# A change to a kernel

A Trainium2 kernel in raw Bass. Each change is traced through the code before it is run; then its result is given, and at the end why.

## The inputs

From the reference program:

~~~python
D_MODEL = 1024
BATCH = 1
SEQ = 256
DEPTH = 2
DEC_BATCH = 8
DEC_SEQ = 1
PAST_LEN = 2048
PAGE_SIZE = 128
POOL_WIDTH = D_MODEL // 2
POOL_WINDOWS = (2, 4, 8, 16)
N_POOL_GROUPS = len(POOL_WINDOWS)
POOL_GROUP = POOL_WIDTH // N_POOL_GROUPS
POOL_STATE = max(POOL_WINDOWS) - 1
SSM_WIDTH = D_MODEL // 2
SSM_GROUP = 16
N_SSM_GROUPS = SSM_WIDTH // SSM_GROUP
SSM_STATE = 64
DT_MIN = 1e-3
DT_MAX = 1e-1
IN_WIDTH = POOL_WIDTH + SSM_WIDTH + 2 * D_MODEL
D_FF = 11 * D_MODEL // 4
N_EXPERTS = 8
TOP_K = 2
D_FF_EXPERT = 7 * D_MODEL // 2
N_DENSE = (DEPTH + 1) // 2
N_MOE = DEPTH // 2
ALPHA = (2.0 * DEPTH) ** 0.25
BETA = (8.0 * DEPTH) ** -0.25
LN_EPS = 1e-5
kernel_name = "hybrid_pool_s5_deepnorm_moe_step"
~~~

The reference program's inputs, by name, type and shape:

~~~text
x_prompt: float32 [1, 256, 1024]
x_sample: float32 [8, 1, 1024]
state_pool: float32 [2, 8, 15, 512]
state_ssm_re: float32 [2, 8, 32, 64]
state_ssm_im: float32 [2, 8, 32, 64]
ln1_g: float32 [2, 1024]
ln1_b: float32 [2, 1024]
w_in: float32 [2, 1024, 3072]
b_in: float32 [2, 3072]
w_pool: float32 [2, 4, 128, 128]
pool_scale: float32 [2, 512]
lambda_re: float32 [2, 32, 64]
lambda_im: float32 [2, 32, 64]
log_dt: float32 [2, 32]
b_re: float32 [2, 32, 64, 16]
b_im: float32 [2, 32, 64, 16]
c_re: float32 [2, 32, 16, 64]
c_im: float32 [2, 32, 16, 64]
d_skip: float32 [2, 32, 16]
w_glu: float32 [2, 512, 512]
b_glu: float32 [2, 512]
w_proj_a: float32 [2, 512, 1024]
w_proj_b: float32 [2, 512, 1024]
w_out: float32 [2, 1024, 1024]
ln2_g: float32 [2, 1024]
ln2_b: float32 [2, 1024]
w_ffn_gate: float32 [1, 1024, 2816]
w_ffn_up: float32 [1, 1024, 2816]
w_ffn_down: float32 [1, 2816, 1024]
w_router: float32 [1, 1024, 8]
b_router: float32 [1, 8]
w_moe_gate: float32 [1, 8, 1024, 3584]
w_moe_up: float32 [1, 8, 1024, 3584]
w_moe_down: float32 [1, 8, 3584, 1024]
~~~

## The kernel

This version passes the check below. Parts that the changes do not touch are left out, as marked.

~~~python
import math
from contextlib import ExitStack
import concourse.bass as bass
from concourse import mybir
F32 = mybir.dt.float32
F32R = mybir.dt.float32r
I32 = mybir.dt.int32
ALU = mybir.AluOpType
ACT = mybir.ActivationFunctionType
AX = mybir.AxisListType
P = 128
D = 1024
KD = D // P
SEQ = 256
NDEC = 8
T = SEQ + NDEC
TILES = ((0, P), (P, P), (2 * P, NDEC))
# ... lines 18 to 32 left out
NFT = FF // P
NE = 8
FE = 7 * D // 2
FCH = 512
NFC = FE // FCH
# ... lines 38 to 45 left out
NBANK = 8
MAXPASS = 3 * NE
C_BIN, C_LN1G, C_LN1B, C_LN2G, C_LN2B, C_PS, C_BG, C_END = 0, 48, 64, 80, 88, 96, 104, 112
def weight_plan(w):
# ... lines 50 to 52 left out
    for l in range(DEPTH):
        win = w["w_in"][l]
        for key, at in [(("ub", l), PW), (("ua", l), 0)] + [(("gate", l, n), PW + SW + 512 * n) for n in range(4)]:
# ... lines 56 to 65 left out
        if l == 0:
# ... lines 67 to 69 left out
            for m in range(4):
                for a in range(0, NFT, 8):
                    b = min(a + 8, NFT)
                    add(("down", m, a), w["w_ffn_down"][0][P * a:P * b, 256 * m:256 * m + 256], b - a, 256)
    return plan
PASS_SLOTS = []
for _f in range(NFC + 1):
    if _f < NFC:
        PASS_SLOTS += [("gate", _f, 0), ("gate", _f, 1), ("up", _f, 0), ("up", _f, 1)]
    if _f > 0:
# ... lines 80 to 86 stand in the diff
    for l in range(DEPTH):
        tiles += [(("ub", l, h), "d") for h in range(3)] + [(("ua", l, m), "a") for m in range(4)]
        if l == 0:
            tiles += [(("ct", l, r), "d") for r in range(2)]
        tiles += [(("ut", l, i), "a") for i in range(3)] + [(("pd", l), "d")]
        tiles += [(("gate", l, m), "a") for m in range(16)]
        tiles += [(("h0", l, r), "a") for r in range(2)] + [(("rows", l, s), "a") for s in range(2)]
        if l == 0:
            tiles += s5_matrices(l)
        tiles += [(("chunk", l, r), "d") for r in range(3)] + [(("mix", l, g), "a") for g in range(4)]
        tiles += [(("pa", l, m), "d") for m in range(KD)]
        tiles += [(("y", l, i), "ad"[i % 2]) for i in range(NG // 4)]
        tiles += [(("yt", l, k), "a") for k in range(4)] + [(("ytd", l), "a"), (("state", l), "a"), (("stated", l), "a")]
        tiles += [(("glu", l, m), "a") for m in range(4)]
        tiles += [(("pb", l, m), "d") for m in range(KD)] + [(("out", l, m), "d") for m in range(KD)]
        tiles += [(("mean", l, 0), "d"), (("var", l, 0), "d")]
        if l == 0:
            for f in range(NFT):
                tiles += [(("fg", f), "a"), (("fu", f), "d")]
                if f == 3:
                    tiles += [(("ct", 1, r), "d") for r in range(2)]
            tiles += s5_matrices(1)
            tiles += [(("down", m), "d") for m in range(KD)] + [(("mean", l, 1), "d"), (("var", l, 1), "d")]
    tiles += [(("logit",), "d")] + [(("xtok", i), "a") for i in range(6)] + [(("pos",), "d")]
    tiles += [(("gather0", 0), "d"), (("gather0", 1), "d")]
    return tiles
class Tiles:
    def __init__(self, tiles):
        self.keys = [k for k, _ in tiles]
        self.filled = {k: i + 1 for i, (k, _) in enumerate(tiles)}
        count = {"a": 0, "d": 0}
        self.emptied = {}
        for k, owner in tiles:
            count[owner] += 1
            self.emptied[k] = (owner, count[owner])
        self.count = count
        self.bank = {k: i % NBANK for i, k in enumerate(self.keys)}
PASS_TILES = [(("scatter", _s), "d", (7, 6, 4, 5)[_s % 4]) for _s in range(6)]
for _f in range(NFC):
# ... lines 126 to 133 stand in the diff
    n_plan = len(plan)
    slot_of = {key: i for i, (key, _, _, _) in enumerate(plan)}
    tiles = Tiles(psum_plan())
    per_pass = Tiles([(k, owner) for k, owner, _ in PASS_TILES])
    pass_bank = {k: b for k, _, b in PASS_TILES}
    assert PER_PASS % RING == 0
    with ExitStack() as ctx:
        def sb(name, shape, dt=F32):
            return ctx.enter_context(nc.sbuf_tensor(name, shape, dt))
        def sem(name):
            return ctx.enter_context(nc.semaphore(name))
# ... lines 145 to 156 left out
        ident = sb("ident", [P, P])
# ... lines 158 to 175 left out
        with ExitStack() as early:
            def sb_early(name, shape):
                return early.enter_context(nc.sbuf_tensor(name, shape, F32))
# ... lines 179 to 188 left out
            xT = sb_early("xT", [P, KD, T])
# ... lines 190 to 195 left out
        hidT_hi = [sb(f"hidT_hi{i}", [P, 4, P], F32R) for i in range(2)]
        hidT_lo = [sb(f"hidT_lo{i}", [P, 4, P], F32R) for i in range(2)]
        rT = r_all[:, 0:KD * T].rearrange("p (k t) -> p k t", k=KD)
        wide_t = wide[:, :].rearrange("p (k t) -> p k t", k=25)
        gates = wide_t[:, 0:16, :]
        mT = wide_t[:, 16:24, :]
        hT = wide_t[:, 0:NFT, :]
        prod = r_all[:, 0:prod_size]
        xstage = wide[:, 0:3 * D].rearrange("p (h n) -> p h n", h=3)
# ... lines 205 to 239 left out
        y_e = ssm[:, 10240:11264]
        pick = block3(11264, 3, P)
        pickg = block3(11648, 3, P)
        spread = ssm[:, 12032:12032 + T]
# ... lines 244 to 252 left out
        prm = r_all[0:96, 0:P]
# ... lines 254 to 258 left out
        bank = [ctx.enter_context(nc.psum_tensor(f"bank{i}", [P, 512], F32)) for i in range(NBANK)]
        landed = [sem(f"weights_landed{i}") for i in range(RING)]
        used = sem("weights_used")
        filled = sem("tiles_filled")
        emptied = {"a": sem("tiles_emptied_by_act"), "d": sem("tiles_emptied_by_dve")}
        x_in, prm_in, layer_in, router_in, lnb_in, stored = map(
            sem, ("x_in", "params_in", "layer_in", "router_in", "lnb_in", "stored"))
# ... lines 266 to 274 left out
        centred, squared, std_ready, norm_ready, x_next = map(
            sem, ("centred", "squared", "std_ready", "norm_ready", "x_next"))
# ... lines 277 to 283 left out
        def tile_in(eng, key):
            eng.wait_ge(filled, tiles.filled[key])
            return bank[tiles.bank[key]]
# ... lines 287 to 289 left out
        def pass_tile_in(eng, key, i):
            eng.wait_ge(filled, i * len(per_pass.keys) + (len(tiles.keys) + per_pass.filled[key]))
            return bank[pass_bank[key]]
        def wait_pass_emptied(eng, key, i, back=0):
            owner, n = per_pass.emptied[key]
            eng.wait_ge(emptied[owner],
                        i * per_pass.count[owner] + (tiles.count[owner] + n - back * per_pass.count[owner]))
# ... lines 297 to 306 left out
        def _(sp):
            for jj in range(CHUNK):
                h, at = jj // 4, 32 * (jj % 4)
                sp.dma_start(xstage[at:at + 32, h, :],
                             w["x_prompt"][0].rearrange("(c j) n -> j c n", j=CHUNK)[jj]).then_inc(x_in, 16)
            sp.dma_start(xstage[0:NDEC, 2, :], w["x_sample"].rearrange("b o n -> (b o) n")).then_inc(x_in, 16)
# ... lines 313 to 331 left out
            npass = sp.value_load(npass_i[0:1, 0:1], min_val=NE, max_val=MAXPASS)
# ... lines 333 to 337 left out
        def _(pool):
# ... lines 339 to 380 left out
            for l in range(DEPTH):
# ... lines 382 to 393 left out
                for r, (one, dec) in enumerate(((re_p, re_s), (im_p, im_s))):
# ... lines 395 to 400 left out
            for i, name in enumerate(("ln2_g", "ln2_b")):
                pool.dma_start(lnb[:, i, :], w[name][DEPTH - 1].partition_broadcast(P)).then_inc(lnb_in, 16)
            for h, (_, m) in enumerate(TILES):
# ... lines 404 to 416 left out
        def _(act):
            def load_layer(l):
                for r, (b, c, s) in enumerate((("b_re", "c_re", "state_ssm_re"), ("b_im", "c_im", "state_ssm_im"))):
# ... lines 420 to 427 left out
            act.dma_start(prm[0:32, :], w["lambda_re"].rearrange("l (q h) p -> (l q) (h p)", h=2)).then_inc(prm_in, 16)
            act.dma_start(prm[32:64, :], w["lambda_im"].rearrange("l (q h) p -> (l q) (h p)", h=2)).then_inc(prm_in, 16)
            act.dma_start(dtrow[64:96, :], w["log_dt"].rearrange("l (q h) -> (l q) h", h=2)).then_inc(prm_in, 16)
            for at, name, n in ((C_BIN, "b_in", 48), (C_LN1G, "ln1_g", 16), (C_LN1B, "ln1_b", 16), (C_LN2G, "ln2_g", 8),
                                (C_LN2B, "ln2_b", 8), (C_PS, "pool_scale", 8), (C_BG, "b_glu", 8)):
                src = w[name].rearrange("l n -> (l n)").rearrange("(r n) -> r n", n=P)[0:n, :]
                act.dma_start(cols[at:at + n, :], src).then_inc(prm_in, 16)
            act.dma_start(dsk[:, :], w["d_skip"].rearrange("l g c -> (l g) c")).then_inc(prm_in, 16)
# ... lines 436 to 441 stand in the diff
            act.activation(tiny[:, 2, :], tiny[:, 1, :], ACT.Exp).then_inc(exp_ready, 1)
            act.wait_ge(trig_arg, 1)
# ... lines 444 to 451 stand in the diff
                        act.activation(w1T[r][:, 4 * i:4 * i + 4, :],
                                       tile_in(act, ("w1t", l, r, i))[:, :].rearrange("p (q n) -> p q n", q=4),
                                       ACT.Copy).then_inc(emptied["a"], 1)
            def mixer(l):
                act.wait_ge(prm_ready, 3)
                for m in range(4):
                    ps = tile_in(act, ("ua", l, m))
                    bias = colT[:, C_BIN + 24 * l + m:C_BIN + 24 * l + m + 1]
                    act.activation(udec[:, m, :], ps[:, SEQ:T], ACT.Identity, bias=bias).then_inc(udec_ready, 1)
# ... lines 461 to 463 left out
                for i in range(3):
                    a, b = 12 * i, min(12 * i + 12, NG)
                    act.activation(ucol[:, a:b, :],
                                   tile_in(act, ("ut", l, i))[:, 0:(b - a) * UC].rearrange("p (g c) -> p g c", c=UC),
                                   ACT.Copy).then_inc(emptied["a"], 1)
                for m in range(16):
                    act.activation(gates[:, m, :], tile_in(act, ("gate", l, m))[:, 0:T], ACT.Tanh, scale=0.5,
                                   bias=colH[:, C_BIN + 24 * l + 8 + m:C_BIN + 24 * l + 9 + m]).then_inc(emptied["a"], 1)
                for r in range(2):
                    act.activation(sprev[r][:, :, NCH:UC],
                                   tile_in(act, ("h0", l, r))[:, 0:P].rearrange("p (b q) -> p q b", q=NQ),
                                   ACT.Copy).then_inc(emptied["a"], 1)
                for s in range(2):
                    n = (PSTATE, NDEC)[s]
                    act.activation(rows[s], tile_in(act, ("rows", l, s))[0:n, :], ACT.Copy).then_inc(emptied["a"], 1)
                if l == 0:
                    transposed_w1(l)
                for g in range(4):
                    act.activation(oaT[:, g, :], tile_in(act, ("mix", l, g))[:, 0:T], ACT.Copy,
                                   scale=colD[:, 4 * l + g:4 * l + g + 1]).then_inc(emptied["a"], 1)
                for i in range(0, NG // 4, 2):
                    to = ytok.rearrange("p j (q h) c -> p h j q c", h=2)[0:UC, 0, :, 2 * i:2 * i + 4, :]
                    act.activation(to,
                                   tile_in(act, ("y", l, i))[0:UC, :].rearrange("p (g j c) -> p j g c", g=4, j=CHUNK),
                                   ACT.Copy).then_inc(emptied["a"], 1)
                for k in range(4):
                    ps = tile_in(act, ("yt", l, k))
                    act.activation(yT[:, k, 0:SEQ], ps[:, 0:SEQ], ACT.Copy, scale=0.5)
                    act.activation(gel[:, k, 0:SEQ], ps[:, 0:SEQ], ACT.Square).then_inc(emptied["a"], 1)
                ps = tile_in(act, ("ytd", l))[:, 0:4 * NDEC].rearrange("p (k b) -> p k b", k=4)
                act.activation(yT[:, :, SEQ:T], ps, ACT.Copy, scale=0.5)
                act.activation(gel[:, :, SEQ:T], ps, ACT.Square).then_inc(emptied["a"], 1)
                if l == 1:
                    act.wait_ge(states_out, 16 * 4)
                act.activation(srow_p[:, :, :], tile_in(act, ("state", l))[0:NQ, 0:2 * P]
                               .rearrange("p (r n) -> p r n", r=2), ACT.Copy).then_inc(emptied["a"], 1)
                act.activation(srow[:, :, :], tile_in(act, ("stated", l))[:, 0:2 * P]
                               .rearrange("p (r n) -> p r n", r=2), ACT.Copy).then_inc(emptied["a"], 1)
# ... lines 502 to 504 left out
                        .then_inc(gelu_tanh, 1)
                act.wait_ge(y_ready, 4 * l + 4)
                for m in range(4):
                    act.activation(gel[:, m, :], tile_in(act, ("glu", l, m))[:, 0:T], ACT.Tanh, scale=0.5,
# ... lines 509 to 520 stand in the diff
                for k in range(KD):
                    act.wait_ge(norm_ready, KD * n + k + 1)
                    act.activation(xT[:, k, :], rT[:, k, :], ACT.Identity, bias=colT[:, at + k:at + k + 1])\
                        .then_inc(x_next, 1)
            def dense_ffn():
                act.wait_ge(rows_out, 16 * 2)
                load_layer(1)
                for f in range(NFT):
                    if f >= 2:
                        wait_emptied(act, ("fu", f - 2))
                    act.activation(silu_f[:, f % 2, :], tile_in(act, ("fg", f))[:, 0:T], ACT.Silu)\
# ... lines 532 to 539 left out
            for i in range(6):
                h, half = i // 2, i % 2
                m = TILES[h][1]
                act.activation(xtok[0:m, h, 512 * half:512 * half + 512], tile_in(act, ("xtok", i))[0:m, :], ACT.Copy)\
# ... lines 544 to 546 left out
            def gathered_hi(ps, n):
                act.activation(xg_hi[:, 4 * n:4 * n + 4, :], ps[:, :].rearrange("p (k s) -> p k s", k=4), ACT.Copy)\
                    .then_inc(xg_hi_ready, 1)
            act.wait_ge(rows_out, 16 * 2 * DEPTH)
            for n in range(2):
                gathered_hi(tile_in(act, ("gather0", n)), n)
            def one_pass(i):
                def weights_hi(s):
                    ring_slot = landed_slot(act, s, i)
                    act.wait_ge(used, i * PER_PASS + (n_plan + s - PAIRS + 1))
                    act.activation(w_hi[s % PAIRS][:, :], ring_slot[:, :], ACT.Copy).then_inc(w_hi_ready, 1)
                def hidden_hi(f):
                    g = (f - 2) % NFC
                    act.wait_ge(used, i * PER_PASS + (n_plan + PASS_SLOTS.index(("down", g, 1)) + 1
                                                      - (PER_PASS if f < 2 else 0)))
                    act.activation(hidT_hi[f % 2][:, :, :], pass_tile_in(act, ("hT", f), i)[:, :]
                                   .rearrange("p (f s) -> p f s", f=4), ACT.Copy).then_inc(hidT_hi_ready, 1)
                for s, (what, f, h) in enumerate(PASS_SLOTS):
# ... lines 565 to 568 left out
                    if (what, h) == ("gate", 1):
                        wait_pass_emptied(act, ("u", (f - 2) % NFC), i, back=int(f < 2))
                        act.activation(silu_e[f % 2], pass_tile_in(act, ("g", f), i)[:, :], ACT.Silu)\
                            .then_inc(emptied["a"], 1)
                        if f == 0:
                            act.activation(spread, pass_tile_in(act, ("spread",), i)[:, 0:T], ACT.Copy)\
                                .then_inc(emptied["a"], 1)
# ... lines 576 to 585 stand in the diff
            act.activation(small3[11], small3[10], ACT.Sqrt).then_inc(fstd_ready, 1)
        @block.vector
        def _(dve):
            n_step = 0
            def step(ins):
# ... lines 591 to 594 left out
            def tt(out, a, b, op):
                return dve.tensor_tensor(out, a, b, op)
            def complex_mul(out, a, b, t):
                tt(t[0], a[0], b[0], ALU.mult)
                step(tt(t[1], a[1], b[1], ALU.mult))
                step(tt(out[0], t[0], t[1], ALU.subtract))
                tt(t[0], a[0], b[1], ALU.mult)
                step(tt(t[1], a[1], b[0], ALU.mult))
                step(tt(out[1], t[0], t[1], ALU.add))
            (DT, ARE, MOD, AIM, RED, ABS, SIN, COS, LBR, LBI, FR, FI, UR, UI, MOD8, T0, T1, T2) = (
                tiny[:, i, :] for i in range(18))
            lre, lim = prmT[:, 0:32], prmT[:, 32:64]
# ... lines 607 to 620 stand in the diff
                step(tt(AIM, lim, DT, ALU.mult))
                step(dve.tensor_scalar(T0, AIM, 1.0 / (2.0 * math.pi), MAGIC, ALU.mult, ALU.add))
                step(dve.tensor_scalar(T0, T0, MAGIC, None, ALU.subtract))
                last = AIM
                for c in TWO_PI:
# ... lines 626 to 644 left out
                step(dve.tensor_scalar(T1, LBR, 1.0, None, ALU.subtract))
# ... lines 646 to 651 left out
                step(tt(FI, FI, T2, ALU.subtract))
                step(tt(FI, FI, T0, ALU.mult))
            def s5_tables(l):
# ... lines 655 to 657 left out
                def wide_pair(p, n):
                    return tuple(x.to_broadcast([P, NQ, n]) for x in p)
                def work_pair(n):
                    return tuple(scr[:, r, 0:NQ * n].rearrange("p (q n) -> p q n", q=NQ) for r in range(2))
                for tab, first in ((powr, (LBR, LBI)), (turn, (UR, UI))):
                    dve.memset(tab[:, 0, :, 0:1], 1.0)
                    dve.memset(tab[:, 1, :, 0:1], 0.0)
                    dve.tensor_copy(tab[:, 0, :, 1:2], first[0][:, L].unsqueeze(2))
                    step(dve.tensor_copy(tab[:, 1, :, 1:2], first[1][:, L].unsqueeze(2)))
# ... lines 667 to 706 left out
            def s5_outputs(l):
                c_wait = tiles.emptied[("ct", l, 1)][1]
# ... lines 709 to 742 left out
            def pooling(l):
# ... lines 744 to 758 left out
                for g, wd in enumerate(WINDOWS):
                    def steps(v, n):
# ... lines 761 to 772 left out
            def states(l):
                L = slice(NQ * l, NQ * l + NQ)
                er, ei = turn[:, 0, :, :], turn[:, 1, :, :]
                ar, ai, dec = (tile_in(dve, ("chunk", l, r)) for r in range(3))
# ... lines 777 to 783 left out
                step(tt(turned[1], turned[1], mixed[1], ALU.subtract))
# ... lines 785 to 789 left out
                for r, op in enumerate((ALU.subtract, ALU.add)):
# ... lines 791 to 794 left out
                    step(tt(sfin[:, r, :].unsqueeze(2), turned[0][:, :, NCH - 1:NCH], turned[1][:, :, NCH - 1:NCH], op))
                wait_emptied(dve, ("h0", l, 1))
                h0 = [sprev[r][:, :, NCH:UC] for r in range(2)]
                lam = [x[:, L].unsqueeze(2).to_broadcast([P, NQ, NDEC]) for x in (LBR, LBI)]
                t = [scr[:, r, 0:NQ * NDEC].rearrange("p (q b) -> p q b", q=NQ) for r in range(2)]
                dec = dec[:, 0:2 * NQ * NDEC].rearrange("p (r q b) -> p r q b", r=2, q=NQ)
                for r, op in enumerate((ALU.subtract, ALU.add)):
# ... lines 802 to 818 left out
            def residual(key, factor):
                for m in range(KD):
                    dve.scalar_tensor_tensor(out=rT[:, m, :], in0=tile_in(dve, (*key, m))[:, 0:T], scalar=factor,
                                             in1=xT[:, m, :], op0=ALU.mult, op1=ALU.add).then_inc(emptied["d"], 1)
            def rsqrt(y, std, v, t):
                step(tt(t, y, y, ALU.mult))
                step(tt(t, t, v, ALU.mult))
                step(dve.tensor_scalar(t, t, -0.5, 1.5, ALU.mult, ALU.add))
# ... lines 827 to 836 stand in the diff
                dve.tensor_scalar(std4[:, 1, :], var, EPS, None, ALU.add).then_inc(emptied["d"], 1)
                wait_emptied(dve, ("var", l, which))
                rsqrt(std4[:, 2, :], None, std4[:, 1, :], std4[:, 3, :])
                at = (C_LN1G + KD * l) if which == 0 else C_LN2G
                for k in range(KD):
                    dve.scalar_tensor_tensor(out=rT[:, k, :], in0=rT[:, k, :], scalar=colT[:, at + k:at + k + 1],
                                             in1=std4[:, 2, :], op0=ALU.mult, op1=ALU.mult).then_inc(norm_ready, 1)
            def mixer(l):
# ... lines 845 to 853 left out
                for m in range(KD):
                    wait_emptied(dve, ("gate", l, m))
                    dve.scalar_tensor_tensor(out=mT[:, m, :], in0=gates[:, m, :], scalar=1.0,
                                             in1=tile_in(dve, ("pa", l, m))[:, 0:T], op0=ALU.add, op1=ALU.mult)\
                        .then_inc(emptied["d"], 1)
                for i in range(1, NG // 4, 2):
                    to = ytok.rearrange("p j (q h) c -> p h j q c", h=2)[0:UC, 1, :, 2 * (i - 1):2 * (i - 1) + 4, :]
                    dve.tensor_copy(to,
                                    tile_in(dve, ("y", l, i))[0:UC, :].rearrange("p (g j c) -> p j g c", g=4, j=CHUNK))\
# ... lines 863 to 868 left out
                for m in range(KD):
                    wait_emptied(dve, ("gate", l, 8 + m))
                    dve.scalar_tensor_tensor(out=gates[:, 8 + m, :], in0=gates[:, 8 + m, :], scalar=1.0,
                                             in1=tile_in(dve, ("pb", l, m))[:, 0:T], op0=ALU.add, op1=ALU.mult)\
                        .then_inc(emptied["d"], 1)
                    wait_emptied(dve, ("pb", l, m))
                    tt(mT[:, m, :], mT[:, m, :], gates[:, 8 + m, :], ALU.add).then_inc(m_ready, 1)
                residual(("out", l), 0.25 / ALPHA)
                layer_norm(l, 0)
            def dense_ffn():
                for f in range(NFT):
                    wait_emptied(dve, ("fg", f))
                    tt(hT[:, f, :], silu_f[:, f % 2, :], tile_in(dve, ("fu", f))[:, 0:T], ALU.mult)\
# ... lines 882 to 893 left out
            def routing():
# ... lines 895 to 904 left out
                tt(LG[:, 0:2, :], ps[:, 0:2 * NE].rearrange("p (h e) -> p h e", e=NE),
                   brt[:, :].unsqueeze(1).to_broadcast([P, 2, NE]), ALU.add)
                tt(LG[0:NDEC, 2, :], ps[0:NDEC, 2 * NE:3 * NE], brt[0:NDEC, :], ALU.add).then_inc(emptied["d"], 1)
                wait_emptied(dve, ("logit",))
                for m, one in ((M1, BEST), (M2, SECOND)):
# ... lines 910 to 914 left out
                    if one is BEST:
                        step(dve.scalar_tensor_tensor(out=LG, in0=BEST, scalar=-3.0e38, in1=LG, op0=ALU.mult, op1=ALU.add))
                tt(SEL, BEST, SECOND, ALU.add).then_inc(sel_ready, 1)
                tt(DIFF, M2, M1, ALU.subtract).then_inc(rexp_arg, 1)
# ... lines 919 to 925 left out
                for i in range(6):
                    h, half = i // 2, i % 2
                    m = TILES[h][1]
                    wait_emptied(dve, ("xtok", i))
                    dve.tensor_copy(acc[0:m, h, 512 * half:512 * half + 512], xtok[0:m, h, 512 * half:512 * half + 512])
                ps = tile_in(dve, ("pos",))
# ... lines 932 to 949 left out
            def slots(out, weight, i, ready):
                for h, (_, m) in enumerate(TILES):
                    ins = dve.tensor_scalar(out[0:m, h, :], iota[0:m, :], pos_of[0:m, h, bass.ds(i, 1)],
                                            weight[0:m, h, bass.ds(i, 1)], ALU.is_equal, ALU.mult)
                ins.then_inc(ready, 1)
            def gathered_lo(ps, n, count):
                dve.wait_ge(xg_hi_ready, count)
                at = slice(4 * n, 4 * n + 4)
                tt(xg_lo[:, at, :], ps[:, :].rearrange("p (k s) -> p k s", k=4), xg_hi[:, at, :], ALU.subtract)\
# ... lines 959 to 965 stand in the diff
            def one_pass(i):
                def hidden_lo(f):
                    dve.wait_ge(hidT_hi_ready, i * NFC + (f + 1))
                    tt(hidT_lo[f % 2][:, :, :], pass_tile_in(dve, ("hT", f), i)[:, :]
                       .rearrange("p (f s) -> p f s", f=4), hidT_hi[f % 2][:, :, :], ALU.subtract)\
                        .then_inc(emptied["d"], 1)
                for s in range(PER_PASS):
                    dve.wait_ge(w_hi_ready, i * PER_PASS + (s + 1))
                    tt(w_lo[s % PAIRS][:, :], ring[(n_plan + s) % RING][:, :], w_hi[s % PAIRS][:, :], ALU.subtract)\
# ... lines 975 to 977 left out
                    if s == 1:
                        wait_pass_emptied(dve, ("spread",), i, back=1)
# ... lines 980 to 985 left out
                    if (what, h) == ("up", 1):
                        wait_pass_emptied(dve, ("g", f), i)
                        wait_pass_emptied(dve, ("hT", (f - 2) % NFC), i, back=int(f < 2))
                        tt(hid_e[f % 2], silu_e[f % 2], pass_tile_in(dve, ("u", f), i)[:, :], ALU.mult)\
                            .then_inc(emptied["d"], 1)
# ... lines 991 to 1000 stand in the diff
                step(dve.memset(mv, 1.0))
                for h, (_, m) in enumerate(TILES):
                    for half in range(2):
                        ins = dve.bn_stats(stats[0:m, h, 6 * half:6 * half + 6], acc[0:m, h, 512 * half:512 * half + 512])
# ... lines 1005 to 1011 left out
                for h, (_, m) in enumerate(TILES):
                    row = acc[0:m, h, :]
                    step(dve.tensor_scalar(row, row, mv[0:m, h, 0:1], Y[0:m, h:h + 1], ALU.subtract, ALU.mult))
# ... lines 1015 to 1023 left out
            dve.memset(spread, 0.0)
            dve.memset(y_e, 0.0).then_inc(scatter_zero, 1)
            for n in range(2):
                gathered_lo(tile_in(dve, ("gather0", n)), n, n + 1)
            dve.wait_ge(npass_ready, 1)
            npass = dve.value_load(npass_i[0:1, 0:1], min_val=NE, max_val=MAXPASS)
            with dve.Fori(0, npass) as i:
                one_pass(i)
            scattered(npass, range(6))
            final_norm(npass * per_pass.count["d"] + (tiles.count["d"] + 6))
        @block.tensor
        def _(pe):
            owed = [0]
            def mm(out, lhsT, rhs, start, stop, signal=None):
                ins = pe.matmul(out, lhsT, rhs, start=start, stop=stop, skip_group_check=True)
                if signal is not None:
                    ins.then_inc(signal, 1)
                elif owed[0]:
                    ins.then_inc(used, 1)
                    owed[0] = 0
                return ins
            def turn_over(out, in_, n, signal=None, at=0):
                ins = pe.transpose(out, in_, ident[at:at + n, at:at + n])
                if signal is not None:
                    ins.then_inc(signal, 1)
                elif owed[0]:
                    ins.then_inc(used, 1)
                    owed[0] = 0
            def claim(key):
                i = tiles.filled[key] - 1
                if i >= NBANK:
                    wait_emptied(pe, tiles.keys[i - NBANK])
                return bank[tiles.bank[key]]
# ... lines 1057 to 1067 left out
            def project(names, slots_, rhs, ready=None):
                for m, name in enumerate(names):
# ... lines 1070 to 1072 left out
                    for s in slots_:
                        wt = slot(s)
# ... lines 1075 to 1109 left out
            def mixer(l):
                for h, (at, m) in enumerate(TILES):
                    ps = claim(("ub", l, h))
                    for k in range(KD):
                        if h == 0:
                            stream(l)(k)
                        wt = slot(("ub", l, k // 4))
# ... lines 1117 to 1165 left out
                wt = slot(("wpool", l))
                for g in range(4):
                    sig = through(filled) if g == 3 else filled
                    mm(claim(("mix", l, g))[:, 0:T], wt[:, g, :], poolT[:, g, :], True, True, sig)
# ... lines 1170 to 1174 left out
                for i in range(NG // 4):
                    ps = claim(("y", l, i))
                    half = i % 2
                    at = NS * half
                    qs = range(4 * (i // 2), 4 * (i // 2) + 4)
                    for n, q in enumerate(qs):
                        mm(ps[0:UC, P * n:P * n + P], ucol[:, 2 * q + half, :], toep[:, 2 * q + half, :], n == 0, False)
                    for n, q in enumerate(qs):
                        for r in range(2):
                            mm(ps[0:UC, P * n:P * n + P], sprev[r][at:at + NS, q, :], vmat[r][at:at + NS, q, 1:NPOW, :],
                               False, n == 3 and r == 1, filled if n == 3 and r == 1 else None)
                wait_emptied(pe, ("y", l, NG // 4 - 2))
                wait_emptied(pe, ("y", l, NG // 4 - 1))
                for k in range(4):
                    ps = claim(("yt", l, k))
                    for j in range(CHUNK):
                        turn_over(ps[:, NCH * j:NCH * j + NCH], ytok[0:NCH, j, 8 * k:8 * k + 8, :], NCH,
                                  filled if j == CHUNK - 1 else None)
                ps = claim(("ytd", l))
                for k in range(4):
                    turn_over(ps[:, NDEC * k:NDEC * k + NDEC], ytok[NCH:UC, 0, 8 * k:8 * k + 8, :], NDEC,
                              filled if k == 3 else None, NCH)
                ps = claim(("state", l))
                for r in range(2):
                    turn_over(ps[0:NQ, P * r:P * r + P], sfin[:, r, :], P, filled if r else None)
                ps = claim(("stated", l))
                for r in range(2):
                    turn_over(ps[:, P * r:P * r + P], sfin_d[:, r, :, :], P,
                              filled if r else None)
# ... lines 1204 to 1207 left out
                for n in range(4):
                    project([("out", l, 2 * n + m) for m in range(2)], [("out", l, n)], mT,
                            lambda k: pe.wait_ge(m_ready, KD * l + k + 1))
                layer_norm(l, 0)
            def layer_norm(l, which):
                n = 2 * l + which
                ps = claim(("mean", l, which))
                for k in range(KD):
                    wait_emptied(pe, ("out", l, k) if which == 0 else ("down", k))
# ... lines 1217 to 1223 stand in the diff
                    for m in range(2):
                        f = 2 * c + m
                        for name, s in (("fg", "w_ffn_gate"), ("fu", "w_ffn_up")):
                            ps = claim((name, f))
                            wt = slot((s, c))
                            for k in range(KD):
                                if f == 0:
                                    pe.wait_ge(x_next, k + 1)
                                sig = filled if k == KD - 1 else None
                                if k == KD - 1 and m == 1:
                                    sig = through(sig)
                                mm(ps[:, 0:T], wt[:, k, P * m:P * m + P], xT[:, k, :], k == 0, k == KD - 1, sig)
# ... lines 1236 to 1238 left out
                for n in range(4):
                    ps = [claim(("down", 2 * n + m)) for m in range(2)]
                    for a in range(0, NFT, 8):
                        wt = slot(("down", n, a))
                        for m in range(2):
                            for kk in range(wt.shape[1]):
                                f = a + kk
                                if n == 0 and m == 0:
                                    wait_emptied(pe, ("fu", f))
                                sig = filled if f == NFT - 1 else None
                                if m == 1 and kk == wt.shape[1] - 1:
                                    sig = through(sig)
# ... lines 1251 to 1267 stand in the diff
            pe.wait_ge(router_in, 32)
            ps = claim(("logit",))
            for h, (at, m) in enumerate(TILES):
                for k in range(KD):
                    if h == 0:
                        pe.wait_ge(x_next, 2 * KD + k + 1)
                    mm(ps[0:m, NE * h:NE * h + NE], xT[:, k, at:at + m], wrt[:, k, :], k == 0, k == KD - 1,
                       filled if h == 2 and k == KD - 1 else None)
            for i in range(6):
                h, half = i // 2, i % 2
                at, m = TILES[h]
                ps = claim(("xtok", i))
                for kk in range(4):
                    turn_over(ps[0:m, P * kk:P * kk + P], xT[:, 4 * half + kk, at:at + m], P, filled if kk == 3 else None)
            pe.wait_ge(sel_ready, 1)
            pe.wait_ge(const_ready, 11)
            ps = claim(("pos",))
            for h in range(4):
                m = TILES[h][1] if h < 3 else P
                for hh in range(min(h + 1, 3)):
                    mk = TILES[hh][1]
                    mat = tri if hh == h else ones
                    mm(ps[0:m, NE * h:NE * h + NE], mat[0:mk, 0:m], route[5][0:mk, hh, :], hh == 0, hh == min(h, 2),
                       filled if h == 3 and hh == 2 else None)
            def gather_tile(ps, n):
                for kk in range(4):
                    k = 4 * n + kk
                    for h, (_, m) in enumerate(TILES):
                        mm(ps[:, P * kk:P * kk + P], xtok[0:m, h, P * k:P * k + P], pick[0:m, h, :],
                           h == 0, h == 2, filled if kk == 3 and h == 2 else None)
            wait_emptied(pe, ("xtok", 5))
            pe.wait_ge(pick_ready, 1)
            for n in range(2):
                gather_tile(claim(("gather0", n)), n)
            for owner in "ad":
                pe.wait_ge(emptied[owner], tiles.count[owner])
            pe.wait_ge(scatter_zero, 1)
            def claim_in_pass(key, i):
                b = pass_bank[key]
                same = [k for k in per_pass.keys if pass_bank[k] == b]
                at = same.index(key)
                wait_pass_emptied(pe, same[at - 1], i, back=int(at == 0))
                return bank[b]
            def split_slot(what, f, h, i):
                s = PASS_SLOTS.index((what, f, h))
                pe.wait_ge(w_lo_ready, i * PER_PASS + (s + 1))
                k = 2 if what == "down" else 4
                return [v[s % PAIRS][:, :].rearrange("p (k n) -> p k n", k=k) for v in (w_hi, w_lo)]
            def mm_split(out, x, wt, start, stop, signal, ends_slot):
                mm(out, x[0], wt[0], start, False)
                mm(out, x[0], wt[1], False, False)
# ... lines 1319 to 1326 stand in the diff
                        mm(ps[0:m, 256:512], spread[:, at:at + m], y_e[:, 256:512], True, True, filled)
                    else:
                        mm(ps[0:m, :], spread[:, at:at + m], y_e[:, 512 * half:512 * half + 512], True, True, filled)
                    assert not owed[0]
            def one_pass(i):
                def products(name, f):
                    what = {"g": "gate", "u": "up"}[name]
                    ps = claim_in_pass((name, f), i)
                    for h in range(2):
                        wt = split_slot(what, f, h, i)
                        for kk in range(4):
                            k = 4 * h + kk
                            mm_split(ps[:, :], (xg_hi[:, k, :], xg_lo[:, k, :]), (wt[0][:, kk, :], wt[1][:, kk, :]),
                                     k == 0, k == KD - 1, filled if k == KD - 1 else None, kk == 3)
                def hidden_transposed(f):
                    wait_pass_emptied(pe, ("u", f), i)
                    ps = claim_in_pass(("hT", f), i)
                    for n in range(4):
                        turn_over(ps[:, P * n:P * n + P], hid_e[f % 2][:, P * n:P * n + P], P, filled if n == 3 else None)
                def down(f):
                    if f == 0:
# ... lines 1348 to 1366 stand in the diff
                    products("g", f)
                    if f == 0:
                        pe.wait_ge(pickg_ready, i + 1)
                        ps = claim_in_pass(("spread",), i)
                        for h, (at, m) in enumerate(TILES):
                            turn_over(ps[:, at:at + m], pickg[0:m, h, :], m, filled if h == 2 else None)
                    else:
                        hidden_transposed(f - 1)
                    products("u", f)
                    if f > 0:
# ... lines 1377 to 1391 stand in the diff
def kernel(**inputs):
    import numpy as _np
    import concourse.bacc as _bacc
    from concourse.bass_utils import run_bass_kernel_spmd as _run
# ... lines 1396 to 1401 left out
    outs = [nc.dram_tensor(f"out_{i}_dram", s, F32, kind="ExternalOutput").ap() for i, s in enumerate(_OUTS)]
# ... lines 1403 to 1405 left out
~~~

## The check

Each version is built for the chip and then run in the instruction-level simulator with its race detector on. The run must end, and the outputs must be finite and agree with the reference within bounds. A version can fail by a data race, a semaphore race, a deadlock, NaN or inf, wrong values, a read of memory that it has not written, or a refusal by the build. The simulator fills memory that was never written with NaN and refuses most reads of bytes that still belong to an earlier tile.

## Change 1, to the kernel above

~~~diff
--- before.py
+++ after.py
@@ -80,7 +80,7 @@
         PASS_SLOTS += [("down", _f - 1, 0), ("down", _f - 1, 1)]
 PER_PASS = len(PASS_SLOTS)
 def psum_plan():
-    tiles = [(("prm",), "d")] + [(("x", k), "ad"[k % 2]) for k in range(KD)]
+    tiles = [(("x", k), "ad"[k % 2]) for k in range(KD)] + [(("prm",), "d")]
     def s5_matrices(l):
         return ([(("w1t", l, r, i), "a") for r in range(2) for i in range(4)]
                 + [(("kern", l, i), "d") for i in range(NG // 4)])
@@ -126,8 +126,8 @@
     PASS_TILES += [(("g", _f), "a", 2 * (_f % 2)),
                    (("hT", _f - 1), "d", 6 + (_f - 1) % 2) if _f > 0 else (("spread",), "a", 7),
                    (("u", _f), "d", 2 * (_f % 2) + 1)]
-PASS_TILES += [(("hT", NFC - 1), "d", 6 + (NFC - 1) % 2), (("gather", 0), "d", 2)]
-PASS_TILES += [(("ye", 0), "a", 4), (("ye", 1), "d", 5), (("gather", 1), "d", 3)]
+PASS_TILES += [(("hT", NFC - 1), "d", 6 + (NFC - 1) % 2), (("gather", 0), "d", 2), (("gather", 1), "d", 3)]
+PASS_TILES += [(("ye", 0), "a", 4), (("ye", 1), "d", 5)]
 def trunk_kernel(nc, w, outs):
     y_prompt, y_sample, pool_p, re_p, im_p, pool_s, re_s, im_s = outs
     plan = weight_plan(w)
@@ -436,6 +436,8 @@
             load_layer(0)
             act.dma_start(wrt[:, :, :], w["w_router"][0].rearrange("(k p) e -> p k e", p=P)).then_inc(router_in, 16)
             act.dma_start(brt[:, :], w["b_router"][0].partition_broadcast(P)).then_inc(router_in, 16)
+            for k in range(0, KD, 2):
+                act.activation(xT[:, k, :], tile_in(act, ("x", k))[:, 0:T], ACT.Copy).then_inc(emptied["a"], 1)
             act.wait_ge(prm_ready, 1)
             act.activation(tiny[:, 0, :], prmT[:, 64:96], ACT.Exp).then_inc(exp_ready, 1)
             act.wait_ge(exp_arg, 1)
@@ -444,8 +446,6 @@
             act.wait_ge(const_ready, 5)
             act.activation(tiny[:, 6, :], tiny[:, 4, :], ACT.Sin).then_inc(trig_ready, 1)
             act.activation(tiny[:, 7, :], tiny[:, 5, :], ACT.Sin, bias=consts[:, 1:2], scale=-1.0).then_inc(trig_ready, 1)
-            for k in range(0, KD, 2):
-                act.activation(xT[:, k, :], tile_in(act, ("x", k))[:, 0:T], ACT.Copy).then_inc(emptied["a"], 1)
             def transposed_w1(l):
                 for r in range(2):
                     for i in range(4):
@@ -509,12 +509,12 @@
                                    bias=colH[:, C_BG + 4 * l + m:C_BG + 4 * l + m + 1]).then_inc(emptied["a"], 1)
             def layer_norm(l, which):
                 n = 2 * l + which
-                for h in range(2):
-                    if h == 0:
-                        act.wait_ge(centred, n + 1)
+                for h in range(4):
+                    if h < 3:
+                        act.wait_ge(centred, 3 * n + h + 1)
                     else:
                         wait_emptied(act, ("mean", l, which))
-                    act.activation(mT[:, 4 * h:4 * h + 4, :], rT[:, 4 * h:4 * h + 4, :], ACT.Square).then_inc(squared, 1)
+                    act.activation(mT[:, 2 * h:2 * h + 2, :], rT[:, 2 * h:2 * h + 2, :], ACT.Square).then_inc(squared, 1)
                 act.activation(std4[:, 0, :], tile_in(act, ("var", l, which))[:, 0:T], ACT.Sqrt, bias=consts[:, 0:1])\
                     .then_inc(std_ready, 1)
                 at = (C_LN1B + KD * l) if which == 0 else C_LN2B
@@ -576,10 +576,10 @@
                         else:
                             hidden_hi(f - 1)
                 hidden_hi(NFC - 1)
-                gathered_hi(pass_tile_in(act, ("gather", 0), i), 0)
+                for n in range(2):
+                    gathered_hi(pass_tile_in(act, ("gather", n), i), n)
                 act.activation(y_e[:, 0:512], pass_tile_in(act, ("ye", 0), i)[:, :], ACT.Copy, scale=1.0 / ALPHA)\
                     .then_inc(emptied["a"], 1)
-                gathered_hi(pass_tile_in(act, ("gather", 1), i), 1)
             with all_passes(act) as i:
                 one_pass(i)
             act.wait_ge(fvar_ready, 1)
@@ -607,14 +607,14 @@
             dve.wait_ge(prm_in, 16 * 11)
             dve.tensor_copy(prm[64:96, :].rearrange("p (h n) -> p h n", h=2),
                             dtrow[64:96, :].unsqueeze(2).to_broadcast([32, 2, NS])).then_inc(prm_rows, 1)
+            for k in range(1, KD, 2):
+                dve.tensor_copy(xT[:, k, :], tile_in(dve, ("x", k))[:, 0:T]).then_inc(emptied["d"], 1)
             ps = tile_in(dve, ("prm",))
             dve.tensor_copy(prmT[:, :], ps[:, 0:96]).then_inc(prm_ready, 1)
             dve.tensor_copy(dskT[:, :], ps[0:GC, 208:272]).then_inc(prm_ready, 1)
             step(dve.tensor_copy(colT[:, :], ps[:, 96:208]))
             dve.tensor_scalar(colH[:, :], colT[:, :], 0.5, None, ALU.mult).then_inc(prm_ready, 1)
             dve.tensor_scalar(colD[:, :], colT[:, C_PS:C_PS + 8], 2.0, None, ALU.mult).then_inc(emptied["d"], 1)
-            for k in range(1, KD, 2):
-                dve.tensor_copy(xT[:, k, :], tile_in(dve, ("x", k))[:, 0:T]).then_inc(emptied["d"], 1)
             def angles():
                 dve.wait_ge(exp_ready, 1)
                 tt(ARE, lre, DT, ALU.mult).then_inc(exp_arg, 1)
@@ -827,10 +827,11 @@
                 step(tt(y, y, t, ALU.mult))
             def layer_norm(l, which):
                 n = 2 * l + which
-                mean = tile_in(dve, ("mean", l, which))[:, 0:T].unsqueeze(1).to_broadcast([P, 4, T])
+                mean = tile_in(dve, ("mean", l, which))[:, 0:T].unsqueeze(1).to_broadcast([P, 2, T])
                 wait_emptied(dve, ("out", l, KD - 1) if which == 0 else ("down", KD - 1))
-                tt(rT[:, 0:4, :], rT[:, 0:4, :], mean, ALU.subtract).then_inc(centred, 1)
-                tt(rT[:, 4:8, :], rT[:, 4:8, :], mean, ALU.subtract).then_inc(emptied["d"], 1)
+                for k in range(0, KD, 2):
+                    tt(rT[:, k:k + 2, :], rT[:, k:k + 2, :], mean, ALU.subtract)\
+                        .then_inc(centred if k < KD - 2 else emptied["d"], 1)
                 var = tile_in(dve, ("var", l, which))[:, 0:T]
                 dve.wait_ge(std_ready, n + 1)
                 dve.reciprocal(std4[:, 2, :], std4[:, 0, :])
@@ -959,7 +960,7 @@
                     .then_inc(emptied["d"], 1)
             def scattered(i, steps):
                 for s in steps:
-                    h, half = s // 2, s % 2
+                    h, half = s % 3, s // 3
                     m = TILES[h][1]
                     part_ = acc[0:m, h, 512 * half:512 * half + 512]
                     tt(part_, part_, pass_tile_in(dve, ("scatter", s), i)[0:m, :], ALU.add).then_inc(emptied["d"], 1)
@@ -991,10 +992,10 @@
                         if f == 2:
                             slots(pick, sel_of, i + 1, pick_ready)
                 hidden_lo(NFC - 1)
-                gathered_lo(pass_tile_in(dve, ("gather", 0), i), 0, i * 2 + 3)
+                for n in range(2):
+                    gathered_lo(pass_tile_in(dve, ("gather", n), i), n, i * 2 + (n + 3))
                 dve.tensor_scalar(y_e[:, 512:1024], pass_tile_in(dve, ("ye", 1), i)[:, :], 1.0 / ALPHA, None, ALU.mult)\
                     .then_inc(emptied["d"], 1)
-                gathered_lo(pass_tile_in(dve, ("gather", 1), i), 1, i * 2 + 4)
             def final_norm(n_done):
                 VAR, STD, Y, TMP = small3[10], small3[11], small3[12], small3[13]
                 dve.wait_ge(emptied["d"], n_done)
@@ -1217,7 +1218,7 @@
                     mm(ps[:, 0:T], avg[:, :], rT[:, k, :], k == 0, k == KD - 1, filled if k == KD - 1 else None)
                 ps = claim(("var", l, which))
                 for k in range(KD):
-                    pe.wait_ge(squared, 2 * n + k // 4 + 1)
+                    pe.wait_ge(squared, 4 * n + k // 2 + 1)
                     mm(ps[:, 0:T], avg[:, :], mT[:, k, :], k == 0, k == KD - 1, filled if k == KD - 1 else None)
             def dense_ffn():
                 for c in range(NFT // 2):
@@ -1251,17 +1252,17 @@
                                 mm(ps[m][:, 0:T], wt[:, kk, P * m:P * m + P], hT[:, f, :], f == 0, f == NFT - 1, sig)
                 layer_norm(0, 1)
             pe.wait_ge(const_ready, 1)
+            pe.wait_ge(x_in, 16 * 9)
+            for k in range(KD):
+                ps = claim(("x", k))
+                for h, (at, m) in enumerate(TILES):
+                    turn_over(ps[:, at:at + m], xstage[0:m, h, P * k:P * k + P], m, filled if h == 2 else None)
             pe.wait_ge(prm_in, 16 * 11)
             pe.wait_ge(prm_rows, 1)
             ps = claim(("prm",))
             turn_over(ps[:, 0:96], prm, 96)
             turn_over(ps[:, 96:208], cols, C_END)
             turn_over(ps[0:GC, 208:272], dsk, DEPTH * NG, filled)
-            pe.wait_ge(x_in, 16 * 9)
-            for k in range(KD):
-                ps = claim(("x", k))
-                for h, (at, m) in enumerate(TILES):
-                    turn_over(ps[:, at:at + m], xstage[0:m, h, P * k:P * k + P], m, filled if h == 2 else None)
             mixer(0)
             dense_ffn()
             mixer(1)
@@ -1319,8 +1320,10 @@
                 mm(out, x[1], wt[0], False, stop, through(signal) if ends_slot else signal)
             def scatter(i):
                 for s in range(6):
-                    h, half = s // 2, s % 2
+                    h, half = s % 3, s // 3
                     at, m = TILES[h]
+                    if h == 0:
+                        wait_pass_emptied(pe, ("ye", half), i, back=1)
                     ps = claim_in_pass(("scatter", s), i)
                     if s == 0:
                         mm(ps[0:m, 0:256], spread[:, at:at + m], y_e[:, 0:256], True, True)
@@ -1348,19 +1351,18 @@
                         for n in range(2):
                             claim_in_pass(("ye", n), i)
                     wait_pass_emptied(pe, ("hT", f), i)
-                    for h in range(2):
-                        wt = split_slot("down", f, h, i)
-                        for kk in range(2):
-                            k = 2 * h + kk
-                            for n in range(2):
-                                end = f == NFC - 1 and k == 3
-                                mm_split(bank[4 + n][:, :], (hidT_hi[f % 2][:, k, :], hidT_lo[f % 2][:, k, :]),
-                                         [v[:, kk, 512 * n:512 * n + 512] for v in wt], f == 0 and k == 0, end,
-                                         filled if end else None, kk == 1 and n == 1)
-                def gather_half(n):
-                    gather_tile(claim_in_pass(("gather", n), i), n)
-                wait_pass_emptied(pe, ("ye", 0), i, back=1)
-                wait_pass_emptied(pe, ("ye", 1), i, back=1)
+                    steps = [(h, kk, n) for h in range(2) for kk in range(2) for n in range(2)]
+                    if f == NFC - 1:
+                        steps = [(h, kk, n) for n in range(2) for h in range(2) for kk in range(2)]
+                    wt = [None, None]
+                    for h, kk, n in steps:
+                        if wt[h] is None:
+                            wt[h] = split_slot("down", f, h, i)
+                        k = 2 * h + kk
+                        end = f == NFC - 1 and k == 3
+                        mm_split(bank[4 + n][:, :], (hidT_hi[f % 2][:, k, :], hidT_lo[f % 2][:, k, :]),
+                                 [v[:, kk, 512 * n:512 * n + 512] for v in wt[h]], f == 0 and k == 0, end,
+                                 filled if end else None, kk == 1 and n == 1)
                 scatter(i)
                 wait_pass_emptied(pe, ("gather", 1), i, back=1)
                 for f in range(NFC):
@@ -1377,15 +1379,13 @@
                         down(f - 1)
                 hidden_transposed(NFC - 1)
                 pe.wait_ge(pick_ready, i + 2)
-                gather_half(0)
+                for n in range(2):
+                    gather_tile(claim_in_pass(("gather", n), i), n)
                 down(NFC - 1)
-                gather_half(1)
             pe.wait_ge(npass_ready, 1)
             npass = pe.value_load(npass_i[0:1, 0:1], min_val=NE, max_val=MAXPASS)
             with pe.Fori(0, npass) as i:
                 one_pass(i)
-            for n in range(2):
-                wait_pass_emptied(pe, ("ye", n), npass, back=1)
             scatter(npass)
 _OUTS = [(1, SEQ, D), (NDEC, 1, D), (DEPTH, 1, PSTATE, PW), (DEPTH, 1, NG, NS), (DEPTH, 1, NG, NS),
          (DEPTH, NDEC, PSTATE, PW), (DEPTH, NDEC, NG, NS), (DEPTH, NDEC, NG, NS)]
~~~

### Trace

1. Hunks in order.
- `psum_plan`: `prm` moves behind the eight `x` tiles.
- `PASS_TILES`: `("gather", 1)` (bank 3) moves ahead of `ye` 0 and 1 (banks 4, 5).
- Act start: the even `xT` copies move ahead of the `prm_ready` wait.
- Act `layer_norm`: four squares of two chunks; `centred` 3 per norm, `squared` 4.
- Act `one_pass`: both `gathered_hi` calls precede the `ye` 0 copy.
- DVE start: odd `xT` copies precede the `prm` copies.
- DVE `layer_norm`: four subtracts of [P, 2, T].
- DVE `scattered`: `h, half = s % 3, s // 3`.
- DVE `one_pass`: both `gathered_lo` calls precede the `ye` 1 copy.
- PE `layer_norm`: new `squared` threshold.
- PE start: `x` transposes before `prm`.
- PE `scatter`: same index map, and a `ye` wait inside.
- PE `down`: last f runs n outermost; pass-start `ye` waits removed.
- PE `one_pass`: both gathers before `down(NFC - 1)`; post-loop `ye` waits removed.

2. Does the new tile order agree on all engines at the start? Keys are x0..x7 then `prm`: `filled` 1..8 and 9, banks 0..7 and bank 0. PE emits x0..x7, then `claim(("prm",))` with i = 8 waits for x0 emptied by Act. DVE empties x1, x3, x5, x7, then `prm`, as its counts 1..4 and 5 say. Act needs only `filled` for its four copies, and `prm_ready` comes later. DVE writes `prm_rows` before its own x waits, so the `prm` transpose is not held by a cycle. This closes.

3. Layer norm, n = 0. DVE does k = 0, 2, 4 with `centred` 1, 2, 3, and k = 6 increments `emptied["d"]`, the one for `mean`. Act waits `3 * n + h + 1` = 1, 2, 3, then `wait_emptied(mean)`. For n = 2, it waits 7, 8, 9 after six earlier increments. PE waits `4 * n + k // 2 + 1`: k = 0, 1 need 1; k = 6, 7 need 4. For n = 2 that is 9..12 after eight. Each square covers precisely the pair the subtract wrote, so the counts close.

4. Scatter. Banks are 7, 6, 4, 5, 7, 6 for s = 0..5. s = 0, 1, 2 read `y_e[:, 0:512]`, and s = 3, 4, 5 the other half. At `h == 0`, s = 0 waits `ye` 0 and s = 3 waits `ye` 1, with back=1. Act alone writes the first half with `emptied["a"]`, DVE the second with `emptied["d"]`. The first pass has `scatter_zero`. s = 2 claims bank 4 behind `ye` 0, s = 3 bank 5 behind `ye` 1. DVE uses the same map for `acc`. Values and order agree here.

5. Pass end tile counts. PE fills hT6, gather 0, gather 1, ye 0, ye 1. In the last `down`, n = 0 ends at (h, kk, n) = (1, 1, 0) with `filled`, and n = 1 ends at (1, 1, 1) with `filled`; that is the order of `PASS_TILES`. DVE empties hT6, gather 0, gather 1, ye 1, matching. Gather 0 claims bank 2 behind g5, gather 1 bank 3 behind u5. `xg_hi` is rewritten only after `filled` from PE work that follows all products, and the Trainium skill's TensorE page says matmuls start and complete in program order. No read is left open.

6. Do the two slots of the last `down` need to be held together? PER_PASS is 7 * 6 = 42 (FE = 3584, FCH = 512, NFC = 7), with down 6 in slots 40 and 41. n outermost calls `split_slot` for 40 and then 41 before slot 40 has been signalled. Act converts slot s after `used >= i * PER_PASS + n_plan + s - PAIRS + 1`. Slot 41 with PAIRS = 2 needs 40 uses in the pass, that is slots 0..39, all already finished. PAIRS itself stands in lines left out; two or more closes this, provided `used` is exact.

7. Is `used` exact? `mm` increments only `signal` when one is given; otherwise, if `owed[0]`, it does `ins.then_inc(used, 1)` and clears it. The body of `through` is left out, but its uses and `owed` fix its role: with no signal the matmul itself carries `used`; with a signal such as `filled`, the use is owed to a later unsignalled instruction. Trace down 6: (0, 1, 1) has `kk == 1 and n == 1` and no signal, so it carries `used` for slot 40. (1, 1, 1) has `filled` and `ends_slot`, so slot 41's use is owed.

8. Who pays it? In the passing kernel `gather_half(1)` followed, and its first matmul, unsignalled (kk = 0, h = 0), carried `used`. That line is gone, and `down(NFC - 1)` is now the final statement of `one_pass`. Does the next trip's scatter pay? Its s = 0 first matmul is unsignalled and would pay if `owed[0]` were 1 when that instruction is emitted. But `owed` is a Python list, and `with pe.Fori(0, npass) as i: one_pass(i)` emits the body once with a runtime count. Before the loop, the logit and `gather_tile` matmuls are unsignalled, so any debt is paid and `owed[0]` is 0 on entry. The loop's scatter matmul is therefore emitted without `used`.

9. The debt left at the end of the emitted body is paid by the first matmul of `scatter(npass)`, after the loop, once. The `assert not owed[0]` holds both times, so the build does not catch it. Every executed pass thus adds 41 to `used`, not 42.

10. Run the passes. After pass 0, `used` = n_plan + 41. In pass i, before PE consumes slot s, `used` is at most n_plan + 41 * i + s. Act needs n_plan + 42 * i + s - PAIRS + 1. It can proceed only if i <= PAIRS - 1. At the last down, where slot 41 is required before slot 40 is signalled, the available amount is n_plan + 41 * i + 40 against n_plan + 42 * i + 42 - PAIRS, so i <= PAIRS - 2. With PAIRS = 2, pass 0 gets through and pass 1 stops at slot 41. `npass` is at least NE = 8, so i reaches 7, and any PAIRS up to 8 stalls.

11. What the stall is: Act waits on `used`, DVE waits on `w_hi_ready`, PE waits on `w_lo_ready`, and only PE raises `used`. That is a closed cycle. A low `used` delays overwrites rather than permitting them, so no race or stale read precedes it.

12. Weighing: the tile orders, norm counts and scatter map close. The lost per-pass `used` increment is certain on every schedule; its only hidden parts are the body of `through` and the value of PAIRS. The forecast is a hang in an early pass of the expert loop.

Verdict before the run: it deadlocks (chance of passing: 10 in 100).

### Result

The version deadlocked.

~~~text
DeadlockException: Deadlock detected!
simulate(): machine quiescent with 13 timeline(s) still parked — deadlock:
  Core 0: DVE waits for ACT, ACT waits for PE, PE waits for DVE.
  The program has branches, so an instruction said to be still to come may never run.
  Core 0: DVE is stuck at I-3251 (TensorTensor, kernel.py:596): w_hi_ready (Sem155) is 86 and must be >= 87. ACT I-1661 (Activation, kernel.py:557) adds 1 on each pass of its loop, and ACT is stuck in that loop at I-1671; 41 more instructions would add to it.
  Core 0: ACT is stuck at I-1671 (Activation, kernel.py:557): weights_used (Sem106) is 161 and must be >= 162. PE I-6685 (Matmult, kernel.py:1039) adds 1 on each pass of its loop, and PE is stuck in that loop at I-6707; 41 more instructions would add to it.
  Core 0: PE is stuck at I-6707 (Matmult, kernel.py:1047): tiles_emptied_by_dve (Sem109) is 185 and must be >= 186. DVE I-3187 (TensorTensor, kernel.py:596) adds 1 on each pass of its loop, and D
~~~

## Trying a fix

Steps 8 and 9 found this fault. ACT's own numbers show it: `weights_used` is 161 of 162 while DVE needs `w_hi_ready` 87, slot 2 of pass 2, after two passes each lost an increment. Slot 41's debt must be paid inside the emitted loop body, after its last read.

~~~diff
--- before.py
+++ after.py
@@ -1383,4 +1383,6 @@
                     gather_tile(claim_in_pass(("gather", n), i), n)
                 down(NFC - 1)
+                turn_over(bank[1][:, 0:P], ident[:, :], P)
+                assert not owed[0]
             pe.wait_ge(npass_ready, 1)
             npass = pe.value_load(npass_i[0:1, 0:1], min_val=NE, max_val=MAXPASS)
~~~

The unsignalled transpose carries slot 41's `used` behind its last matmul, so every executed pass adds 42 and both gathers stay ahead of the last down. The new risk is its write to bank 1. `hidden_transposed(NFC - 1)` already waited until DVE emptied u6 there, and the next tile, u0, starts afresh on the same engine. Later stages have not run yet and could hide another fault, but their counts close. Chance of passing: 90 in 100.

The patched version passed the check.

The patched version passed: with the transpose inside the emitted body, every pass reaches its end and the increment lost per pass is back. It was not run on a chip. The patch cures the fault and keeps both gathers ahead of the last `down`. It adds one transpose into bank 1 per pass, whose result nothing reads. That `through` defers slot 41's use rests on left-out lines.

## Why change 1 failed

The deciding rule is the code's semaphore arithmetic: the `Fori` body is emitted once, so a use still owed at its end, with none owed on entry, is left out of every executed pass and is paid only once, after the loop. Before the change, `gather_half(1)` followed `down(NFC - 1)` and its first unsignalled matmul paid. A chip would hang too (not run): the same waits are never met.

The trace in hindsight. Steps 7 to 9 decided it: the owed use, the missing payer and the body emitted once. The patched version's pass bears them out.

Step 11, "PE waits on `w_lo_ready`", is false for this run: PE waits on `tiles_emptied_by_dve`, 185 against 186. That fits the `spread` claim behind `("scatter", 4)`: 135 trunk tiles emptied by DVE + 2 * 23 + 5. The claim precedes the transpose that pays slot 1's use, so the cycle still closes.

Step 10, "It can proceed only if i <= PAIRS - 1", is too loose for slot 2. Slot 1's use is paid only by the `spread` transpose, so one use of the pass is counted and i <= PAIRS - 2 is needed. Its example stop, pass 1 at slot 41, rested on PAIRS = 2, and is false even then: by this tighter bound pass 1 would already stop at slot 2. The message shows pass 2, slot 2, which with one counted use gives n_plan 78 and PAIRS 3.

The role of `through` and the value of PAIRS rested on left-out lines; the runs bear out the lost increments.

To carry over. When a change moves the last weight-consuming matmul to the end of a `Fori` body and its increment is deferred in a Python variable, check that an instruction emitted later in the same body pays it, or that the body is entered with the same use owed, so that an instruction at its head is emitted with the increment. Then recount the semaphore per executed pass.
